# A change to a kernel

A Trainium2 kernel in Tile. Each change is traced through the code before it is run; then its result is given, and at the end why.

## The inputs

From the reference program:

~~~python
D_MODEL = 1024
BATCH = 1
SEQ = 1024
DEPTH = 1
CHUNK = 64
N_MIXERS = 3
N_HEADS = 16
HEAD_DIM = D_MODEL // N_HEADS
Q_BLOCK = 128
SG_CHUNK = 128
SG_WIDTH = D_MODEL
SG_GROUPS = 8
SG_GROUP_DIM = SG_WIDTH // SG_GROUPS
CONV_WIDTH = 31
D_FF = 4 * D_MODEL
N_A = (DEPTH + 2) // N_MIXERS
N_B = (DEPTH + 1) // N_MIXERS
N_C = DEPTH // N_MIXERS
EPS = 1e-6
D_MIX = D_MODEL
D_POOL = D_MIX // 4
POOL_WINDOWS = (2, 4, 8, 16)
N_POOL_GROUPS = len(POOL_WINDOWS)
POOL_GROUP = D_POOL // N_POOL_GROUPS
D_RWKV = D_MIX - D_POOL
HEAD_SIZE = 64
N_RWKV_HEADS = D_RWKV // HEAD_SIZE
D_DECAY_LORA = 64
D_AAA_LORA = 64
D_GATE_LORA = 128
D_RWKV_IN = 3 * D_RWKV + D_DECAY_LORA + D_AAA_LORA + D_GATE_LORA
D_IN = D_POOL + D_RWKV_IN
N_GROUPS = 4
EXPERTS_PER_GROUP = 8
N_EXPERTS = N_GROUPS * EXPERTS_PER_GROUP
TOP_K = 2
D_EXPERT = D_MODEL // 4
ROW_BLOCK = 128
LN_EPS = 1e-5
LNX_EPS = 64e-5
DEEPNORM_ALPHA = (2.0 * DEPTH) ** 0.25
DEEPNORM_BETA = (8.0 * DEPTH) ** -0.25
def setup_inputs(seed=0):
    out = dict(first_inputs(seed))
    for name, value in second_inputs(seed + 1).items():
        if name != "x":
            out[name + "_2"] = value
    return out
def setup_inputs(seed=0):
    import zlib
    import numpy as np
    out = dict(_drawn_inputs(seed))
    spreads = {}
    factors = {'norm_mix': 4.219,
     'fox_q_norm': 5.695,
     'fox_k_norm': 6.257,
     'a0_2': 4.622,
     'k_k_2': 23.644,
     'k_a_2': 3.193,
     'lnx_b_2': 28.92,
     'ln1_b_2': 3.768,
     'router_group_b_2': 4.998,
     'router_expert_b_2': 7.635,
     'ln2_b_2': 5.52,
     'w_up_2': 4.148,
     'lnx_g_2': 3.401}
    for name, (base, spread) in spreads.items():
        noise = np.random.default_rng([zlib.crc32(name.encode()), seed]).standard_normal(out[name].shape)
        drawn = base * np.exp(spread * noise) if base else spread * noise
        out[name] = __import__('jax').numpy.asarray(drawn.astype(out[name].dtype))
    for name, factor in factors.items():
        out[name] = (out[name] * factor).astype(out[name].dtype)
    return out
~~~

## The kernel

This version passes the check below. Parts that the changes do not touch are left out, as marked.

~~~python
from contextlib import ExitStack, nullcontext
import concourse.bass as bass
import concourse.tile as tile
from concourse import mybir
from concourse.masks import make_identity
F = mybir.dt.float32
R = mybir.dt.float32r
I32 = mybir.dt.int32
AF = mybir.ActivationFunctionType
ALU = mybir.AluOpType
AX = mybir.AxisListType
PSUM = bass.MemoryType.PSUM
DRAM = bass.MemoryType.DRAM
P = 128
T = 1024
D = 1024
KT = 8
# ... lines 18 to 38 left out
        self.ident = self.ident_r.bitcast(F)
# ... lines 40 to 61 left out
    def pool(self, name, bufs, space=bass.MemoryType.SB, side=None):
        return self.tc.tile_pool(name=name, bufs=bufs, space=space, side=side, reuse_waits="tile")
    def uid(self, s):
        self.n += 1
        return f"{s}_{self.n}"
# ... lines 67 to 73 left out
        nc.vector.tensor_tensor(lo, raw, hi.bitcast(F), op=ALU.subtract)
        return hi, lo
    PRODUCT_STEPS = 8
    def product_steps(self, ps, w, f0, xh, xl, halves=(0, 1), rows=(0, 1)):
# ... lines 78 to 86 left out
    def product(self, psum, tag, w, f0, xh, xl, halves=(0, 1)):
        ps = [psum.tile([P, HB], F, tag=tag, name=self.uid(tag)) for _ in halves]
        for _ in self.product_steps(ps, w, f0, xh, xl, halves):
# ... lines 90 to 93 left out
        mm(ps, wh, xh, start=start, stop=False)
        mm(ps, wh, xl, start=False, stop=False)
        mm(ps, wl, xh, start=False, stop=stop)
# ... lines 97 to 102 left out
        nc.vector.tensor_tensor(lo, x, hi.bitcast(F), op=ALU.subtract)
    def columns(self, dst, psum, name, rows):
        return self.turned_columns(dst, psum, name, self.column_rows(rows, self.nc.sync), sum(n for _, n in rows))
    def column_rows(self, rows, queue):
        stage = self.wts.tile([P, P], F, name=self.uid("colrow"), tag="colrow", bufs=1)
        at = 0
# ... lines 109 to 114 left out
        ps = psum.tile([P, HB], F, name=self.uid("colps"), tag="sm")
# ... lines 116 to 140 left out
    ps = psum.tile([P, HB], F, tag="sm", name=K.uid("adps"))
# ... lines 142 to 146 left out
def modulated(K, a, xd):
    nc = K.nc
    hi, lo = K.acts
    with ExitStack() as s:
# ... lines 151 to 155 left out
        xs = xpool.tile([P, KT, T], F, name="xs")
# ... lines 157 to 213 left out
        def applied(c):
            for k in range(4 * c, 4 * c + 4):
                for th in range(2):
                    sl = slice(th * HB, (th + 1) * HB)
                    scale, bias = gs[:, k:k + 1], K.mod[:, k:k + 1]
# ... lines 219 to 224 left out
        K.b_ada = cols[:, 8:56]
        norm_mix, K.norm_mlp = cols[:, 56:64], cols[:, 64:72]
        K.gq = K.first.tile([P, 1], F, name="gq")
        nc.vector.tensor_scalar(K.gq, gains[:, 0:1], 0.125, None, op0=ALU.mult)
        K.gk = gains[:, 1:2]
# ... lines 230 to 233 left out
        K.cact = K.first.tile([P, 8], F, name="cact")
        nc.vector.tensor_tensor(K.cact, cols[:, 0:8], e, op=ALU.mult)
        K.mod = K.first.tile([P, 48], F, name="mod")
# ... lines 237 to 248 left out
    K.first = es.enter_context(K.pool("first", 1))
# ... lines 250 to 260 left out
    def add(self, gen, pace=None, lead=0.0):
# ... lines 262 to 279 left out
        while self.streams and not (until is not None and until in self.marks):
# ... lines 281 to 297 left out
def fox(K, a, h, xd, es):
# ... lines 299 to 302 left out
    K.od = K.dram.tile([KT, P, T], F, name="od")
# ... lines 304 to 306 left out
    with ExitStack() as s:
# ... lines 308 to 340 left out
        nc.scalar.activation(fe, fe, AF.Exp, scale=-1.0)
# ... lines 342 to 344 left out
        on = pool.tile([NH, T], F, name="fone", tag="vl", bufs=2)
        nc.vector.memset(on, 1.0)
        nc.vector.tensor_tensor_scan(fz, on, fe, 0.0, op0=ALU.mult, op1=ALU.add)
        nc.vector.tensor_copy(nfr, fz)
        nc.vector.tensor_tensor(fe, fz, nfr.bitcast(F), op=ALU.subtract)
# ... lines 350 to 354 left out
        of = lambda i: ep if i < 2 else cp
# ... lines 356 to 369 left out
        half = [slice(th * HB, (th + 1) * HB) for th in range(2)]
        def projections():
            for p in range(8):
                for j in (1, 0, 2):
                    ps = [pj.tile([P, HB], F, tag="pj", name=K.uid("pj")) for _ in range(2)]
                    it = K.product_steps(ps, w, j * D + p * P, hh, hl)
                    for g in range(K.PRODUCT_STEPS):
                        before = {1: ("values", p - 1, 0), 0: ("values", p - 1, 1), 2: ("operands", p, 1)}[j]
                        yield dict(cost=1.3, need=(before,) if g == 5 and before[1] >= 0 else ())
# ... lines 379 to 381 left out
                        if g in (5, 7):
                            th = (g - 5) // 2
                            nc.scalar.activation(raws[j, p][:, half[th]], ps[th], AF.Copy)
# ... lines 385 to 387 left out
        def norms():
            for p in range(8):
                for j in (1, 0):
                    yield dict(need=(("raw", j, p, 1),))
                    raw = raws[j, p]
                    for th in range(2):
                        sq = pool.tile([P, HB], F, tag="sq", name=K.uid("sq"), bufs=1)
                        sl = pool.tile([P, HB], R, tag="sql", name=K.uid("sql"), bufs=1)
                        nc.scalar.activation(sq, raw[:, half[th]], AF.Square)
                        sh = pool.tile([P, HB], R, tag="sqh", name=K.uid("sqh"), bufs=1)
                        nc.vector.tensor_copy(sh, sq)
                        nc.gpsimd.tensor_tensor(sl, sq, sh.bitcast(F), op=ALU.subtract)
# ... lines 400 to 403 left out
                        row = pool.tile([2, HB], F, tag="row", name=K.uid("row"), bufs=1)
                        nc.scalar.activation(row, ps[:2], AF.Copy)
# ... lines 406 to 413 left out
                    rr = pool.tile([8, HB], R, tag="sqh", name=K.uid("irb"), bufs=1)
# ... lines 415 to 427 left out
        def operands(j, p, raw, e, th):
# ... lines 429 to 432 left out
            bl, bh = (slice(0, 64), slice(64, 128)) if j == 0 else (slice(64, 128), slice(0, 64))
            nc.scalar.activation(A[0:64, sl], src, AF.Copy)
            nc.scalar.activation(B[bh, sl], src, AF.Copy)
            if e == 0:
                own = A[0:64, sl]
            elif j == 0:
                own = B[bh, sl]
            else:
                own = hr[64:128].bitcast(R)
                nc.scalar.activation(own, src, AF.Copy)
            nc.vector.tensor_tensor(B[bl, sl], src, own.bitcast(F), op=ALU.subtract)
        def values():
            for p in range(8):
                for th in range(2):
                    old = ("att", 2 * p - 3)
                    yield dict(cost=0.5, need=(("raw", 2, p, th),) + ((old,) if old[1] >= 0 else ()), after=0.92, bank="sm", hold=1.6)
# ... lines 449 to 455 left out
                    for j in range(4):
                        nc.tensor.transpose(pst[:, j * P:(j + 1) * P], vt[:, th * HB + j * P:th * HB + (j + 1) * P], K.ident)
                    pv4 = pst.rearrange("p (j e d) -> p j e d", j=4, e=2)
                    nc.scalar.activation(vh[:, th * 4:th * 4 + 4, :, 0:64], pv4, AF.Copy)
                    nc.vector.tensor_tensor(vl[:, th * 4:th * 4 + 4], pv4, vh[:, th * 4:th * 4 + 4, :, 0:64].bitcast(F), op=ALU.subtract)
                    W.mark(("values", p, th))
        def maxima():
            for hd in range(NH):
# ... lines 464 to 485 left out
                nc.tensor.transpose(psm[:KT, :P], mm, K.ident)
# ... lines 487 to 491 left out
        def attention():
            late = []
            def scores(hd, th, st):
                i = hd % NB
                t0 = max(st * P, th * HB)
                wd = (th + 1) * HB - t0
                ps = sc.tile([P, HB], F, tag="sc", name=K.uid("sps"))
                diagonal = st * P >= th * HB
                nc.tensor.matmul(ps[:, :wd], kb[i][:, st * P:(st + 1) * P], qb[i][:, t0:t0 + wd], start=True, stop=False)
                nc.tensor.matmul(ps[:, :wd], ka[i][:, st * P:(st + 1) * P], qa[i][:, t0:t0 + wd], start=False, stop=not diagonal)
# ... lines 502 to 504 left out
                nc.scalar.activation(pe[:, :wd], ps[:, :wd], AF.Exp, bias=nlo[:, st, hd:hd + 1])
# ... lines 506 to 508 left out
                eng = nc.vector if st % 3 == 1 else nc.gpsimd
                eng.tensor_tensor(pl[:, :wd], pe[:, :wd], ph[:, :wd].bitcast(F), op=ALU.subtract)
                late.append((hd, th, st, ph, pl, t0 - th * HB, wd))
            def weighted():
                hd, th, st, ph, pl, o0, wd = late.pop(0)
                vh, vl = vals[hd // 2]
                e, ns = hd % 2, 4 * (th + 1)
                if st == 0:
                    box["po"] = pv.tile([P, HB], F, tag="pv", name=K.uid("pv"))
                po = box["po"]
                nc.tensor.matmul(po[:66, o0:o0 + wd], vh[:, st, e], ph[:, :wd], start=st == 0, stop=False)
                nc.tensor.matmul(po[:64, o0:o0 + wd], vl[:, st, e], ph[:, :wd], start=False, stop=False)
                nc.tensor.matmul(po[:66, o0:o0 + wd], vh[:, st, e], pl[:, :wd], start=False, stop=st == ns - 1)
                if st == ns - 1:
                    finish(hd, th, po)
            def finish(hd, th, po):
# ... lines 525 to 527 left out
                nc.scalar.activation(ot, po[:66], AF.Copy)
# ... lines 529 to 534 left out
                nc.sync.dma_start(rb, rden[hd:hd + 1, sl].to_broadcast([64, HB]))
# ... lines 536 to 551 left out
            for hd, th in turns:
                for st in range(4 * (th + 1)):
                    wd = (th + 1) * HB - max(st * P, th * HB)
                    yield dict(cost=wd / 470, need=(("max", hd), ("values", hd // 2, 1)), after=7.22)
                    scores(hd, th, st)
                    if len(late) > LAG:
                        weighted()
            for _ in range(LAG):
# ... lines 560 to 570 left out
        def parts_of_o():
            for p, t0, t1 in [(p, 0, 2) for p in range(7)] + [(7, 0, 1), (7, 1, 2)]:
                yield dict(need=(("o", p, t1 - 1),), after=10.0, gap=1.0)
                sl = slice(t0 * HB, t1 * HB)
# ... lines 575 to 579 left out
        def outs():
            def weights(g, j):
                return [K.weight(wblock(a["fox_w_out"][0], 4 * j, 4, (2 * g + n) * P, P), 4, P) for n in range(2)]
            def steps(ps, wts, j, n, th, qs):
                for q in qs:
# ... lines 585 to 589 left out
            for g in range(4):
                wts = weights(g, 0)
                for n in range(2):
                    for th in range(2):
                        ps = pj.tile([P, HB], F, tag="pj", name=K.uid("fo"))
                        yield from steps(ps, wts, 0, n, th, range(4))
                        yield dict(need=("gate", "x1"))
                        added(ps, 2 * g + n, half[th])
            for th in range(2):
                sl = half[th]
                total = pool.tile([P, HB], F, tag="adacc", name=K.uid("sumsq"), bufs=1)
                for g in range(4):
                    ps = [pj.tile([P, HB], F, tag="pj", name=K.uid("fo")) for _ in range(2)]
                    wts = weights(g, 1)
                    for n, qs in [(n, qs) for qs in ((0, 1, 2), (3,)) for n in range(2)] if (g, th) == (0, 0) else [(0, range(4)), (1, range(4))]:
                        yield from steps(ps[n], wts, 1, n, th, qs)
                        if qs[-1] == 3:
# ... lines 607 to 609 left out
                            sq = total if f == 0 else pool.tile([P, HB], F, tag="sq", name=K.uid("sq"), bufs=1)
                            nc.scalar.activation(sq, x1[f][:, sl], AF.Square)
                            if f > 0:
                                eng = nc.vector if (f, th) == (7, 1) else nc.gpsimd
                                eng.tensor_tensor(total, total, sq, op=ALU.add)
                W.add(second_norm(th, total))
        def second_norm(th, total):
            sl = half[th]
            h_ = pool.tile([P, HB], R, tag="sqh", name=K.uid("sqh"), bufs=1)
# ... lines 619 to 627 left out
            nc.scalar.activation(sd, ps, AF.Sqrt, bias=eps_col, scale=1.0 / D)
            nc.vector.reciprocal(r, sd)
            for k in range(KT):
# ... lines 631 to 637 left out
                else:
                    nc.scalar.activation(t, t, AF.Identity, bias=sh)
                    nc.scalar.activation(hh[k][:, sl], t, AF.Copy)
# ... lines 641 to 649 left out
def mlp(K, a, x, h):
# ... lines 651 to 653 left out
    with ExitStack() as s:
# ... lines 655 to 658 left out
        acc = [pool.tile([P, HB], F, tag="adacc", name=K.uid("adacc"), bufs=2) for _ in range(2)]
        for b in range(8):
            uh = [pool.tile([P, T], R, tag="uh", name=K.uid("uh")) for _ in range(4)]
            ul = [pool.tile([P, T], R, tag="ul", name=K.uid("ul")) for _ in range(4)]
            if b == 1:
                second_columns(K, a, sm)
            for halves in ((0,), (1,)) if b == 0 else ((0, 1),):
                for j in range(4):
                    for th, ps in zip(halves, K.product(pin, "pin", w1, (b * 4 + j) * P, hh, hl, halves)):
                        sl = slice(th * HB, (th + 1) * HB)
# ... lines 669 to 673 left out
                    if halves == (1,):
                        for k in range(4 * (j % 2), 4 * (j % 2) + 4):
                            ada_load(K, a, 5, j // 2, k, acc[j // 2], pool)
            for f in range(8):
# ... lines 678 to 680 left out
                for th in range(2):
                    sl = slice(th * HB, (th + 1) * HB)
# ... lines 683 to 687 left out
def rsqrt(K, pool, x, n, tag):
# ... lines 689 to 694 left out
    for _ in range(3):
# ... lines 696 to 709 left out
def parts(K, pool, x, tag, low, eng=None):
# ... lines 711 to 713 left out
    (eng or K.nc.gpsimd).tensor_tensor(l, x, h.bitcast(F), op=ALU.subtract)
    return h, l
def inv_root(K, pool, psum, sq, scale, bias, g):
    nc = K.nc
    ps = psum.tile([P, HB], F, tag="sm" + g, name=K.uid("irs"))
    if g:
        nc.tensor.matmul(ps[:2], K.bones.bitcast(F), sq, start=True, stop=True)
    else:
        sh, sl = parts(K, pool, sq, "sqh", "ta")
        nc.tensor.matmul(ps[:2], K.bones, sh, start=True, stop=False)
        nc.tensor.matmul(ps[:2], K.bones, sl, start=False, stop=True)
    row = pool.tile([2, HB], F, tag="sq" + g, name=K.uid("irow"), bufs=1)
    nc.scalar.activation(row, ps[:2], AF.Copy)
    c = pool.tile([P, 8], F, tag="irc" + g, name=K.uid("irc"), bufs=2)
    nc.sync.dma_start(c, row.rearrange("e (c n) -> e c n", n=8))
    if bias is None:
        nc.vector.tensor_scalar(c, c, scale, None, op0=ALU.max)
    else:
        nc.vector.tensor_scalar(c, c, scale, bias, op0=ALU.mult, op1=ALU.add)
# ... lines 733 to 736 left out
    rr = pool.tile([4, HB], R, tag="sq" + g + "h", name=K.uid("irb"), bufs=1)
# ... lines 738 to 740 left out
    nc.tensor.matmul(pb, K.sel, rr, start=True, stop=True)
    return pb
def inv_root_soon(K, pool, psum, sq, scale, bias):
    nc = K.nc
    ps = psum.tile([P, HB], F, tag="smd", name=K.uid("irs"))
    for b in range(4):
        nc.tensor.matmul(ps[:, 2 * b:2 * b + 2], sq[:, b * P:(b + 1) * P], K.bones.bitcast(F), start=True, stop=True)
    c = pool.tile([P, 8], F, tag="ircd", name=K.uid("irc"), bufs=2)
    nc.vector.tensor_scalar(c, ps[:, 0:8], scale, bias, op0=ALU.mult, op1=ALU.add)
    r = rsqrt(K, pool, c, 8, "irrd")
    pb = psum.tile([P, HB], F, tag="smd", name=K.uid("irbc"))
    for b in range(4):
        for e in range(2):
            nc.tensor.matmul(pb[64 * e:64 * e + 64, b * P:(b + 1) * P], r[:, 2 * b + e:2 * b + e + 1].to_broadcast([P, 64]), K.ident,
# ... lines 755 to 774 left out
    K.cols2 = mu, omu, hw0, ha0, hka, bka, kk_c, rk_c, lg, lb, psc
class Pools:
    def __init__(self, one, *others):
        self.one, self.others = one, others
    def tile(self, shape, dt, tag, **more):
        pool = next((p for p, tags in self.others if tag in tags), self.one)
        return pool.tile(shape, dt, tag=tag, **more)
def second_mix(K, a, x, xpool_exit):
    nc, tc = K.nc, K.tc
    CH, NC = 64, 8
    NP = 6
    EC = 0.6065306597126334
    w = a["w_in_2"][0]
    x2d = K.dram.tile([KT, P, T], F, name="x2d")
    mixd = K.dram.tile([KT, P, T], F, name="mixd")
    hi, lo = K.acts
    for k in range(KT):
        for hf in range(2):
            sl = slice(hf * HB, (hf + 1) * HB)
            K.split(hi[k][:, sl], lo[k][:, sl], x[k][:, sl])
        nc.gpsimd.dma_start(x2d[k], x[k])
    xpool_exit()
    K.late = K.ctx.enter_context(K.pool("late", 1, side="right"))
    tail = K.front.enter_context(K.pool("rw_tail", 1))
    with ExitStack() as s:
# ... lines 800 to 806 stand in the diff
        ch = s.enter_context(K.pool("rw_ch", 1, PSUM))
        ob = s.enter_context(K.pool("rw_o", 1, PSUM))
        mu, omu, hw0, ha0, hka, bka, kk_c, rk_c, lg, lb, psc = K.cols2
        bones, sel = K.bones, K.sel
        bb = cst.tile([P, P], R, name="bb")
        b0 = pool.tile([P, P], F, tag="NT", name="bb0")
        nc.vector.memset(b0, 0.0)
        nc.vector.memset(b0[0:64, 0:64], 1.0)
        nc.vector.memset(b0[64:128, 64:128], 1.0)
        nc.vector.tensor_copy(bb, b0)
        mask = cst.tile([P, 2, CH], F, name="cmask")
        nc.vector.memset(mask, 1.0)
        for q in range(2):
            for v in range(2):
                m = mask[64 * q:64 * q + 64, v]
                nc.gpsimd.affine_select(out=m, in_=m, pattern=[[1, CH]], compare_op=ALU.is_gt if v == 0 else ALU.is_ge,
                                        fill=0.0, base=0, channel_multiplier=-1)
        eye = cst.tile([P, CH], F, name="eye")
        for q in range(2):
            nc.vector.tensor_copy(eye[64 * q:64 * q + 64], K.ident[64 * q:64 * q + 64, 64 * q:64 * q + 64])
        reset = cst.tile([P, NC, CH], F, name="reset")
# ... lines 828 to 856 left out
        state = cst.tile([P, CH], F, name="state")
        el = cst.tile([P, NC, CH + 1], F, name="el")
        nc.vector.memset(el[:, :, 0:1], 1.0)
        CS = 4 * (16 * CH + 16)
        bd = K.dram.tile([2, NC, CS], F, name="bd")
        invd = [K.dram.tile([2, NC, CS], F, name=f"invd{i}") for i in range(2)]
        zero = pool.tile([P, 2 * NC * CS // P], F, tag="N", name="zero")
# ... lines 864 to 866 left out
        def diag(d, e):
            v = d[e]
            return bass.AP(tensor=v.tensor, offset=v.offset, ap=[[16 * CH + 16, 4 * NC], [CH, 16], [1, 16]])
        def by_rows(d, e):
            return d[e, :, 0:CH * CH].rearrange("c (s t) -> s c t", t=CH)
        def project(f0):
            return K.product(pj, "pj", w, f0, hi, lo)
        def shifted(ft, out):
            for hf, ps in enumerate(project(256 + ft * P)):
                z = out(hf)
                nc.scalar.activation(z, ps, AF.Copy, scale=omu[:, ft:ft + 1])
                nc.vector.scalar_tensor_tensor(z[:, 1:], ps[:, :HB - 1], mu[:, ft:ft + 1], z[:, 1:], op0=ALU.mult, op1=ALU.add)
                if hf == 1:
# ... lines 880 to 882 left out
        def chunked(t_):
            return t_.rearrange("p (c t) -> p c t", c=NC)
        za = cst.tile([P, T], F, name="za")
        shifted(18, lambda hf: za[:, hf * HB:(hf + 1) * HB])
        nc.scalar.activation(za[0:64], za[0:64], AF.Tanh)
        zg = cst.tile([P, T], F, name="zg")
        shifted(19, lambda hf: zg[:, hf * HB:(hf + 1) * HB])
        nc.scalar.activation(zg, zg, AF.Tanh, scale=0.5)
        nc.vector.tensor_scalar(zg, zg, 0.5, 0.5, op0=ALU.mult, op1=ALU.add)
        for j in range(2):
            for hf, ps in enumerate(project(j * P)):
                pb = pool.tile([P, HB + 16], F, tag="Em", name=K.uid("pb"))
                s2 = pool.tile([P, HB + 16], F, tag="N", name=K.uid("pbs"))
                nc.vector.tensor_copy(pb[:, :16], phist[:, j])
                nc.scalar.activation(pb[:, 16:], ps, AF.Copy)
# ... lines 898 to 901 left out
                steps = ((2, 64, 128),) if j == 0 else ((2, 0, 128), (4, 0, 128), (8, 64, 128))
                win = {0: s2, 64: s2}
                cur = s2
                for n_, (sh, p0, p1) in enumerate(steps):
                    nx = pool.tile([P, HB + 16], F, tag=("NT", "N")[n_ % 2], name=K.uid("pbs"))
# ... lines 907 to 912 left out
                for q in (0, 64):
                    r = slice(q, q + 64)
                    nc.vector.scalar_tensor_tensor(df[r], win[q][r, 16:], icol[r, j], pb[r, 16:], op0=ALU.mult, op1=ALU.subtract)
                    if hf == 0:
# ... lines 917 to 920 left out
                po = pool.tile([P, HB], F, tag="y", name=K.uid("yo"))
                nc.scalar.activation(po, pm, AF.Copy, scale=psc[:, j:j + 1])
                nc.sync.dma_start(mixd[j, :, hf * HB:(hf + 1) * HB], po)
        routing_setup(K, pool)
        def removal_key(p, k):
            c1 = slice(p, p + 1)
            sq = pool.tile([P, HB], F, tag="sq", name=K.uid("sq"))
            nc.scalar.activation(sq, k, AF.Square, scale=kk_c[:, c1])
            pb = inv_root(K, pool, sm, sq, 1e-24, None, "")
            kk = pool.tile([P, HB], F, tag="kk", name=K.uid("kk"), bufs=2)
            nc.vector.scalar_tensor_tensor(kk, k, kk_c[:, c1], pb, op0=ALU.mult, op1=ALU.mult)
            return kk
        def unit(p, hf, r, k, v, kk):
            t0 = hf * HB
            tsl = slice(t0, t0 + HB)
            fs = slice(p * P, (p + 1) * P)
            c1 = slice(p, p + 1)
            ps = sm.tile([P, HB], F, tag="sm", name=K.uid("pw"))
            nc.tensor.matmul(ps, wau[0:64, fs], za[0:64, tsl], start=True, stop=True)
            lw = pool.tile([P, HB], F, tag="lw", name=K.uid("lw"))
            nc.scalar.activation(lw, ps, AF.Tanh, bias=hw0[:, c1], scale=0.5)
            nc.vector.tensor_scalar(lw, lw, 1.0, -0.5 * EC, op0=ALU.add, op1=ALU.mult)
            L = pool.tile([P, HB], F, tag="L", name=K.uid("L"))
            nc.vector.tensor_tensor_scan(L, reset.rearrange("p c t -> p (c t)"), lw, 0.0, op0=ALU.mult, op1=ALU.add)
            nc.scalar.activation(el[:, :, 1:], chunked(L), AF.Exp)
            en = L
            nc.scalar.activation(en, L, AF.Exp, scale=-1.0)
            lam = pool.tile([P, NC], F, tag="lam", name=K.uid("lam"), bufs=3)
            nc.vector.tensor_copy(lam, el[:, :, CH])
            ps = sm.tile([P, HB], F, tag="sm", name=K.uid("pa"))
            nc.tensor.matmul(ps, wau[64:128, fs], za[64:128, tsl], start=True, stop=True)
            ta = pool.tile([P, HB], F, tag="ta", name=K.uid("ta"))
            nc.scalar.activation(ta, ps, AF.Tanh, bias=ha0[:, c1], scale=0.5)
# ... lines 954 to 960 stand in the diff
            nc.vector.scalar_tensor_tensor(ta, ta, 1.0, kk, op0=ALU.add, op1=ALU.mult)
            for e in range(2):
                q = slice(64 * e, 64 * e + 64)
                nc.vector.scalar_tensor_tensor(bk[q, :, e], chunked(ta[q]), 0.5, chunked(en[q]), op0=ALU.mult, op1=ALU.mult)
                nc.vector.tensor_tensor(bk[q, :, 1 - e], chunked(kn[q]), chunked(en[q]), op=ALU.mult)
            nc.vector.scalar_tensor_tensor(kn, r, rk_c[:, c1], kn, op0=ALU.mult, op1=ALU.mult)
            bh, bl = parts(K, pool, kn, "boh", "ta")
            ps = sm.tile([P, HB], F, tag="sm", name=K.uid("pbo"))
            nc.tensor.matmul(ps, bb, bh, start=True, stop=False)
            nc.tensor.matmul(ps, bb, bl, start=False, stop=True)
# ... lines 971 to 984 stand in the diff
            for g in range(2):
                ps = st.tile([P, 4, P], F, tag="st", name=K.uid("tps"))
                for c in range(4):
                    nc.tensor.transpose(ps[:, c], bk[:, 4 * g + c].rearrange("p a t -> p (a t)"), K.ident)
                nc.scalar.activation(tk[:, 4 * g:4 * g + 4].rearrange("p c e t -> p c (e t)"), ps, AF.Copy)
            UV = [pool.tile([P, NC, CH], F, tag=f"UV{e}", name=K.uid("UV"), bufs=2) for e in range(2)]
            ps = st.tile([P, NC, CH], F, tag="st", name=K.uid("vps"))
            halves = [(slice(64 * e, 64 * e + 64), slice(64 - 64 * e, 128 - 64 * e)) for e in range(2)]
            for c in range(NC):
                for q, o in halves:
# ... lines 995 to 1000 stand in the diff
                nc.sync.dma_start(Bi[32 * e:32 * e + 32], diag(bd, e))
            Ti = pool.tile([64, 16, 16], F, tag="Ti", name=K.uid("Ti"))
            tmp = pool.tile([64, 8, 8, 8], F, tag="Tm", name=K.uid("Tm"))
            M = pool.tile([64, 8, 8], F, tag="TM", name=K.uid("TM"))
            nc.vector.memset(Ti, 0.0)
            nc.vector.memset(Ti.rearrange("p a b -> p (a b)")[:, 0:256:17], 1.0)
            def two(x, r0, r1, c0, c1):
                v = x[:, 0:8, 0:8]
                v = bass.AP(tensor=v.tensor, offset=v.offset, ap=[v.ap[0], [8 * 16 + 8, 2], v.ap[1], v.ap[2]])
                return v[:, :, r0:r1, c0:c1]
            for t in range(1, 8):
                m = tmp.rearrange("p a b c -> p (a b) c")[:, 0:2 * t, 0:t].rearrange("p (v c) s -> p v c s", v=2)
                nc.vector.tensor_tensor(m, two(Ti, 0, t, 0, t).rearrange("p v s c -> p v c s"),
                                        two(Bi, 0, t, t, t + 1).rearrange("p v s o -> p v o s").to_broadcast([64, 2, t, t]), op=ALU.mult)
                nc.vector.tensor_reduce(two(Ti, t, t + 1, 0, t).rearrange("p v o c -> p v (o c)"), m, AX.X, ALU.add)
            full = [64, 8, 8, 8]
            nc.vector.tensor_tensor(tmp, Ti[:, 0:8, 0:8].rearrange("p s c -> p c s").unsqueeze(1).to_broadcast(full),
                                    Bi[:, 0:8, 8:16].rearrange("p s u -> p u s").unsqueeze(2).to_broadcast(full), op=ALU.mult)
            nc.vector.tensor_reduce(M, tmp, AX.X, ALU.add)
            nc.vector.tensor_tensor(tmp, M.rearrange("p u c -> p c u").unsqueeze(1).to_broadcast(full),
                                    Ti[:, 8:16, 8:16].unsqueeze(2).to_broadcast(full), op=ALU.mult)
# ... lines 1022 to 1024 left out
            Dm = pool.tile([P, NC, CH], F, tag="Dm", name=K.uid("Dm"))
            Em = pool.tile([P, NC, CH], F, tag="Em", name=K.uid("Em"))
# ... lines 1027 to 1030 left out
            def prod(name, lhs, rhs):
                ps = st.tile([P, NC, CH], F, tag="pr", name=K.uid(name))
                for c in range(NC):
                    for e in range(2):
                        q = slice(64 * e, 64 * e + 64)
                        nc.tensor.matmul(ps[q, c], lhs(q, c, e), rhs(q, c, e), start=True, stop=True)
                return ps
            def mat(tag):
                return pool.tile([P, NC, CH], F, tag=tag, name=K.uid(tag))
            B = lambda q, c, e: S[q, e, c, 0:CH]
            of = lambda m: (lambda q, c, e: m[q, c])
            NT = mat("NT")
            nc.gpsimd.tensor_tensor(NT, eye.unsqueeze(1).to_broadcast([P, NC, CH]), Dm, op=ALU.subtract)
            ps = prod("pNT", B, of(Dm))
            nc.vector.tensor_tensor(NT, ps, NT, op=ALU.add)
            X = Em
            for n_ in range(3):
                ps = prod("pX", of(NT), of(X))
# ... lines 1049 to 1088 stand in the diff
            ps = sm.tile([P, HB], F, tag="smd", name=K.uid("pmu"))
            nc.tensor.matmul(ps, bb, yh, start=True, stop=False)
            nc.tensor.matmul(ps, bb, yl, start=False, stop=True)
            nc.vector.scalar_tensor_tensor(y, ps, -1.0 / 64, y, op0=ALU.mult, op1=ALU.add)
            sq = pool.tile([P, HB], F, tag="sqd", name=K.uid("sq"))
            nc.scalar.activation(sq, y, AF.Square)
            end = p == NP - 1 and hf == 1
            if end:
                pg = sm.tile([P, HB], F, tag="sm", name=K.uid("pg"))
                nc.tensor.matmul(pg, gup[:, fs], zg[:, tsl], start=True, stop=True)
                pb = inv_root_soon(K, pool, sm, sq, 1.0 / 64, 64e-5)
            else:
                pb = inv_root(K, pool, sm, sq, 1.0 / 64, 64e-5, "d")
            nc.vector.scalar_tensor_tensor(y, y, lg[:, c1], pb, op0=ALU.mult, op1=ALU.mult)
            nc.vector.scalar_tensor_tensor(y, y, lb[:, c1], bv, op0=ALU.add, op1=ALU.add)
# ... lines 1104 to 1107 left out
            if p == NP - 1 and hf == 1:
                return parts(K, pool, y, "sqdh", "sqd", nc.vector)
# ... lines 1110 to 1112 left out
        for p in range(NP):
            z = {}
            for n_, ft in (("zk", 6 + p), ("zr", p), ("zv", 12 + p)):
                def out(hf, n_=n_):
                    z[n_, hf] = pool.tile([P, HB], F, tag=n_, name=K.uid(n_), bufs=2)
                    return z[n_, hf]
                shifted(ft, out)
                if n_ == "zk":
                    kk = [removal_key(p, z["zk", hf]) for hf in range(2)]
            for hf in range(2):
                last = unit(p, hf, z["zr", hf], z["zk", hf], z["zv", hf], kk[hf])
        bufs = {"zk": 2, "zr": 2, "zv": 2, "kk": 2}
        tile = lambda tag: tail.tile([P, HB], F, tag=tag, name=K.uid("o" + tag), bufs=bufs.get(tag, 1))
        vs = [[tile(t) for t in two] for two in (("zk", "zr"), ("zv", "kk"), ("zk", "zr"), ("zv", "kk"), ("lw", "L"))]
        vs += [None] + vs[:2]
        consts = tile("N")
        aident = consts[:, HB - P:]
        nc.vector.tensor_scalar(aident, K.ident, 2.0 ** 0.25, None, op0=ALU.mult)
        output_weights(K, a)
        for tt in range(KT // 2):
            output_part(K, pj, "pj", x2d, mixd, aident, tt, vs[tt], lambda c, ps: nc.scalar.activation(vs[tt][c], ps, AF.Copy))
    gains = [[tile(t) for t in two] for two in (("ta", "boh"), ("sq", "sqh"))]
    return output_mix(K, a, x2d, mixd, last, vs, aident, consts, gains)
def output_weights(K, a):
    wh, wl = K.acts
    for k in range(KT):
        for c in range(2):
            sl = slice(c * HB, (c + 1) * HB)
# ... lines 1141 to 1143 left out
def output_part(K, psum, tag, x2d, mixd, aident, tt, xs, use, last=()):
    nc = K.nc
    wh, wl = K.acts
    tsl = slice(tt * P, (tt + 1) * P)
# ... lines 1148 to 1152 left out
    for c in range(2):
        sl = slice(c * HB, (c + 1) * HB)
        xk = xs[c].rearrange("p (k t) -> p k t", k=4)
        nc.sync.dma_start(xk, x2d[4 * c:4 * c + 4, :, tsl].rearrange("k p t -> p k t"))
        ps = psum.tile([P, HB], F, tag=tag, name=K.uid("opart"))
        for k, (mh, ml) in enumerate(m):
# ... lines 1159 to 1163 left out
def output_mix(K, a, x2d, mixd, last, vs, aident, m, gains):
    nc = K.nc
    ex = Experts(K, a)
    with ExitStack() as s:
# ... lines 1168 to 1181 left out
        nc.sync.dma_start(rb[:, 0:4], a["router_group_b_2"].to_broadcast([P, 4]))
        nc.sync.dma_start(rb[:, 4:36], a["router_expert_b_2"].to_broadcast([P, 32]))
        for n, to in zip(("ln1_g_2", "ln1_b_2"), gains):
            for c in range(2):
                nc.sync.dma_start(to[c], a[n][:, c * HB:(c + 1) * HB].to_broadcast([P, HB]))
        gain, bias = gains
        for n_, tt in enumerate((4, 0, 1, 2, 3, 5, 6, 7)):
            tsl = slice(tt * P, (tt + 1) * P)
            v = vs[tt]
            at = slice(tt % 4 * P, (tt % 4 + 1) * P)
            mh, ml = (x[:, at] for x in last[tt // 4])
            stats = pool.tile([P, 2, 6], F, tag="lns", name=K.uid("lns"), bufs=2)
            if tt < KT // 2:
                src = v
                for c in range(2):
                    sl = slice(c * HB, (c + 1) * HB)
# ... lines 1198 to 1208 left out
            mean, scale, shift = normalize(K, pool, stats, tt < KT // 2)
            for c in range(2):
                sl = slice(c * HB, (c + 1) * HB)
                if tt < KT // 2:
                    nc.scalar.activation(v[c], v[c], AF.Identity, bias=shift, scale=scale)
                    nc.vector.tensor_tensor(v[c], v[c], gain[c], op=ALU.mult)
                    nc.vector.tensor_tensor(v[c], v[c], bias[c], op=ALU.add)
                else:
                    nc.vector.scalar_tensor_tensor(v[c], src[c], mean, gain[c], op0=ALU.subtract, op1=ALU.mult)
                    nc.vector.scalar_tensor_tensor(v[c], v[c], scale, bias[c], op0=ALU.mult, op1=ALU.add)
# ... lines 1219 to 1222 left out
            for g in range(2):
                pt = ht.tile([P, 4, P], F, tag="ht", name=K.uid("ht"))
                for q in range(4):
                    nc.tensor.transpose(pt[:, q], v[g][:, q * P:(q + 1) * P], K.ident)
                h_ = pool.tile([P, 4, P], F, tag=f"h{g}", name=K.uid("hT"), bufs=1)
                nc.scalar.activation(h_, pt, AF.Copy)
# ... lines 1229 to 1245 left out
def routing_setup(K, pool):
    nc = K.nc
    c = K.late
    K.hd = K.dram.tile([T + P, D], F, name="hd")
    K.acc = K.dram.tile([T + P, D], F, name="acc")
    K.logits = c.tile([P, KT, 36], F, name="logits")
    K.assign = c.tile([P, 4 + KT + 1, 32], R, name="assign")
    nc.vector.tensor_scalar(K.assign[:, 4], K.ones[:, 0:32], 0.0, None, op0=ALU.mult)
    u = pool.tile([P, P], F, tag="N", name="before0")
    nc.vector.memset(u, 1.0)
    nc.gpsimd.affine_select(out=u, in_=u, pattern=[[1, P]], compare_op=ALU.is_gt, fill=0.0, base=0, channel_multiplier=-1)
    K.before = c.tile([P, P], R, name="before")
    nc.vector.tensor_copy(K.before, u)
    K.rev = c.tile([P, 8], F, name="rev")
    nc.gpsimd.iota(K.rev, pattern=[[-1, 8]], base=8, channel_multiplier=0, allow_small_or_imprecise_dtypes=True)
    K.iota = c.tile([P, P], F, name="iota")
    nc.gpsimd.iota(K.iota, pattern=[[1, P]], base=0, channel_multiplier=0, allow_small_or_imprecise_dtypes=True)
    K.spare = c.tile([P, 1], F, name="spare")
    nc.gpsimd.iota(K.spare, pattern=[[0, 1]], base=T + 1, channel_multiplier=1, allow_small_or_imprecise_dtypes=True)
    K.slots = c.tile([P, 32, 2], F, name="slots")
    K.sent = c.tile([P, KT, 2, 3], F, name="sent")
    fill = pool.tile([P, HB], F, tag="NT", name="fill")
# ... lines 1268 to 1271 left out
def route(K, pool, psum, t0, t1, tag, tags):
# ... lines 1273 to 1276 left out
    at = [0]
# ... lines 1278 to 1289 left out
    def wide(ap, k):
        return ap.unsqueeze(2).to_broadcast([P, G, k])
    def first_max(x, k):
# ... lines 1293 to 1295 left out
        nc.vector.tensor_tensor(o, x, wide(m, k), op=ALU.is_equal)
        nc.vector.tensor_tensor(o, o, K.rev[:, 8 - k:].unsqueeze(1).to_broadcast([P, G, k]), op=ALU.mult)
        m2 = t(G)
        nc.vector.tensor_reduce(m2, o, AX.X, ALU.max)
        nc.vector.tensor_tensor(o, o, wide(m2, k), op=ALU.is_equal)
# ... lines 1301 to 1304 left out
    nc.vector.tensor_tensor(ge, gl, wide(gm, 4), op=ALU.subtract)
# ... lines 1306 to 1310 left out
    nc.vector.tensor_tensor(em, elg.rearrange("p t (g e) -> p t g e", g=4), og.unsqueeze(3).to_broadcast([P, G, 4, 8]), op=ALU.mult)
# ... lines 1312 to 1328 left out
    for o in (o1, o2):
        a = t(G, 4, 8)
        nc.vector.tensor_tensor(a, og.unsqueeze(3).to_broadcast([P, G, 4, 8]), o.unsqueeze(2).to_broadcast([P, G, 4, 8]), op=ALU.mult)
# ... lines 1332 to 1334 left out
    for j in range(G):
        before = 4 + t0 + j
        nc.vector.tensor_tensor(K.assign[:, before + 1], K.assign[:, before].bitcast(F), new[:, j].bitcast(F), op=ALU.add)
    ps = psum.tile([P, HB], F, tag=tag, name=K.uid("pos"))
    nc.tensor.matmul(ps[:, :G * 32], K.before, new.rearrange("p t e -> p (t e)"), start=True, stop=False)
# ... lines 1340 to 1342 left out
    n = [t(G) for _ in range(2)]
    at_k = t(G, 32)
    for k in range(2):
# ... lines 1346 to 1348 left out
        nc.vector.tensor_tensor(rows, A[k].unsqueeze(3).to_broadcast([P, G, 32, 2]),
                                sent[:, :, k, 0:2].unsqueeze(2).to_broadcast([P, G, 32, 2]), op=ALU.mult)
# ... lines 1351 to 1359 left out
    def places():
        for k in range(2):
            nc.vector.tensor_tensor(at_k, A[k], K.iota[:, 0:32].unsqueeze(1).to_broadcast([P, G, 32]), op=ALU.mult)
# ... lines 1363 to 1369 left out
    nc.vector.tensor_scalar(m, rows, 0.0, K.spare, op0=ALU.is_equal, op1=ALU.mult)
    nc.vector.scalar_tensor_tensor(m, rows, -1.0, m, op0=ALU.add, op1=ALU.add)
    ids = pool.tile([P, n], I32, name=K.uid("ids"))
    K.listed = nc.vector.tensor_copy(ids, m).ins
# ... lines 1374 to 1378 left out
        self.K = K
        self.w = [a[n][0] for n in ("exp_gate_2", "exp_up_2", "exp_down_2")]
        self.pool = K.ctx.enter_context(K.pool("mo_raw", self.RAW, side="right"))
        self.more = None
# ... lines 1383 to 1395 left out
def experts(K, a, ex, out):
    nc, tc = K.nc, K.tc
    with ExitStack() as s:
        cst = s.enter_context(K.pool("mo_c", 1))
        ex.more = s.enter_context(K.pool("mo_more", ex.MORE))
# ... lines 1401 to 1405 left out
        def parts_of(raws, u, on_pool=False, down_on_pool=True):
            h = wp.tile([P, 2048], R, tag="hi", name=K.uid("mhi"))
            l = wp.tile([P, 2048], R, tag="lo", name=K.uid("mlo"))
            for m in range(2):
# ... lines 1410 to 1415 left out
                nc.scalar.activation(view(h), src, AF.Copy)
# ... lines 1417 to 1423 left out
        def turned_rows(xg):
# ... lines 1425 to 1427 left out
            for g in range(2):
                ps = tp.tile([P, 4, P], F, tag="tp", name=K.uid("xtp"))
                for q in range(4):
                    nc.tensor.transpose(ps[:, q], xv[:, 4 * g + q], K.ident)
                nc.scalar.activation(xh[:, 4 * g:4 * g + 4], ps, AF.Copy)
                nc.vector.tensor_tensor(xl[:, 4 * g:4 * g + 4], ps, xh[:, 4 * g:4 * g + 4].bitcast(F), op=ALU.subtract)
            return xh, xl
        def gate_up(x, units):
            xh, xl = x
            ps = gu.tile([P, HB], F, tag="gu", name=K.uid("gu"))
            for u in range(2):
                h, l = units[u]
                for k in range(4):
                    q, sl = 4 * u + k, slice(k * HB, (k + 1) * HB)
# ... lines 1442 to 1451 left out
        def turned_hidden(sg):
            pt = tp.tile([P, 4, P], F, tag="tp", name=K.uid("htp"))
            sv = sg.rearrange("s (p k) -> s k p", k=2)
            for q in range(2):
                nc.tensor.transpose(pt[:, q], sv[:, q], K.ident)
            hh = pool.tile([P, 2, P], R, tag="hh", name=K.uid("hh"))
            hl = pool.tile([P, 2, P], R, tag="hl", name=K.uid("hl"))
            nc.scalar.activation(hh, pt[:, 0:2], AF.Copy)
            nc.vector.tensor_tensor(hl, pt[:, 0:2], hh.bitcast(F), op=ALU.subtract)
            return hh, hl
        def down(hid, unit, tok, wgt):
# ... lines 1463 to 1465 left out
            for f in range(2):
                ps = yp.tile([P, HB], F, tag="y", name=K.uid("yps"))
                for q in range(2):
                    sl = slice(q * D + f * HB, q * D + (f + 1) * HB)
# ... lines 1470 to 1472 left out
                nc.scalar.activation(y[:, f * HB:(f + 1) * HB], ps, AF.Copy, scale=wgt)
# ... lines 1474 to 1519 left out
        for n, tag in (("ln2_g_2", "xh"), ("ln2_b_2", "xl")):
            gains.append(pool.tile([P, D], F, tag=tag, name=n))
            nc.sync.dma_start(gains[-1], a[n].to_broadcast([P, D]))
# ... lines 1523 to 1525 left out
        v = [ex.pool.tile([P, 2048], F, tag="raw", name=K.uid("v"))[:, :D] for _ in range(KT - 1)]
# ... lines 1527 to 1532 left out
        for n0, n1 in ((0, 1), (1, 3), (3, 5), (5, 6), (6, 8)):
# ... lines 1534 to 1547 left out
            for tt in range(n0, n1):
                scale = r_[:, tt - n0:tt - n0 + 1]
# ... lines 1550 to 1562 left out
    ps = psum.tile([P, HB], F, tag="tp", name="cnt")
# ... lines 1564 to 1592 left out
    row = cst.tile([1, 64], I32, name="ov_row")
    nc.sync.dma_start(row, rd.rearrange("(o j) v -> o (j v)", o=1))
    places = cst.tile([P, P], F, name="ov_places")
    nc.vector.tensor_scalar(places, K.iota, 32.0, None, op0=ALU.mult)
# ... lines 1597 to 1601 left out
        ps = psum.tile([P, HB], F, tag="tp", name="ov_list")
        here = cst.tile([P, P], F, name="ov_here")
        nc.vector.tensor_scalar(here, places, base.bitcast(F), None, op0=ALU.add)
# ... lines 1605 to 1610 left out
        one = lambda w: w[bass.ds(e, 1)].rearrange("o r f -> (o r) f")
# ... lines 1612 to 1618 left out
        K = Core(ctx, tc)
# ... lines 1620 to 1638 left out
~~~

## The check

Each version is built for the chip and then run in the instruction-level simulator with its race detector on. The run must end, and the outputs must be finite and agree with the reference within bounds. A version can fail by a data race, a semaphore race, a deadlock, NaN or inf, wrong values, a read of memory that it has not written, or a refusal by the build. The simulator fills memory that was never written with NaN and refuses most reads of bytes that still belong to an earlier tile. Tile gives a tile its slot at its first write; tiles of one tag take their slots in the order in which the code first writes them, while other ready work may be reordered; a deadlock over slots is found when the kernel is built.

## Change 1, to the kernel above

~~~diff
--- before.py
+++ after.py
@@ -800,7 +800,7 @@
         cst = s.enter_context(K.pool("rw_c", 1))
         rest = s.enter_context(K.pool("rw", 1))
         wide = s.enter_context(K.pool("rw_ar", 1, side="right"))
-        pool = Pools(rest, (tail, ("zk", "zr", "zv", "kk", "lw", "L", "ta", "boh", "sq", "sqh", "N", "sqd", "sqdh")), (wide, ("ar", "bk")))
+        pool = Pools(rest, (tail, ("zk", "zr", "zv", "kk", "lw", "L", "ta", "boh", "sq", "sqh", "N", "sqd", "sqdh")), (wide, ("ar", "bk", "ax")))
         pj = s.enter_context(K.pool("rw_pj", 2, PSUM))
         sm = s.enter_context(K.pool("rw_sm", 1, PSUM))
         st = s.enter_context(K.pool("rw_st", 1, PSUM))
@@ -954,7 +954,7 @@
             kn = pool.tile([P, HB], F, tag="lw", name=K.uid("kn"))
             nc.scalar.activation(kn, ta, AF.Identity, bias=bka[:, c1], scale=hka[:, c1])
             nc.vector.tensor_tensor(kn, kn, k, op=ALU.mult)
-            ar = pool.tile([P, NC, 2, CH], F, tag="ar", name=K.uid("ar"), bufs=3)
+            ar = pool.tile([P, NC, 2, CH], F, tag="ar", name=K.uid("ar"), bufs=2)
             bk = pool.tile([P, NC, 2, CH], F, tag="bk", name=K.uid("bk"), bufs=1)
             nc.vector.scalar_tensor_tensor(ar[:, :, 0], chunked(kk), -1.0, el[:, :, 0:CH], op0=ALU.mult, op1=ALU.mult)
             nc.vector.tensor_tensor(ar[:, :, 1], chunked(r), el[:, :, 1:], op=ALU.mult)
@@ -971,14 +971,13 @@
             bv = pool.tile([P, HB], F, tag="bv", name=K.uid("bv"), bufs=3)
             nc.vector.tensor_tensor(bv, ps, v, op=ALU.mult)
             S = pool.tile([P, 2, NC, P], F, tag="S", name=K.uid("S"), bufs=2)
-            for g in range(2):
-                two_ps = [st.tile([P, 4, P], F, tag=t_, name=K.uid("sps")) for t_ in ("st", "pr")]
-                for c in range(4):
-                    for e, ps in enumerate(two_ps):
-                        q = slice(64 * e, 64 * e + 64)
+            for e in range(2):
+                q = slice(64 * e, 64 * e + 64)
+                for g in range(2):
+                    ps = st.tile([P, 4, P], F, tag=("st", "pr")[g], name=K.uid("sps"))
+                    for c in range(4):
                         nc.tensor.matmul(ps[:, c], bk[q, 4 * g + c].rearrange("p a t -> p (a t)"),
                                          ar[q, 4 * g + c].rearrange("p a t -> p (a t)"), start=True, stop=True)
-                for e, ps in enumerate(two_ps):
                     nc.vector.tensor_tensor(S[:, e, 4 * g:4 * g + 4], ps,
                                             mask.rearrange("p v t -> p (v t)").unsqueeze(1).to_broadcast([P, 4, P]), op=ALU.mult)
             tk = pool.tile([P, NC, 2, CH], F, tag="tk", name=K.uid("tk"), bufs=2)
@@ -995,6 +994,18 @@
                     nc.tensor.matmul(ps[o, c], v[q, c * CH:(c + 1) * CH], K.ident[q, q], start=True, stop=True)
             for e, (q, o) in enumerate(halves):
                 nc.scalar.activation(UV[e][o], ps[o], AF.Copy)
+            av = pool.tile([P, NC, 2, CH], F, tag="ax", name=K.uid("av"))
+            ps = st.tile([P, NC, CH], F, tag="st", name=K.uid("atp"))
+            for c in range(NC):
+                for q, _ in halves:
+                    nc.tensor.matmul(ps[q, c], ar[q, c, 0], K.ident[q, q], start=True, stop=True)
+            nc.scalar.activation(av[:, :, 0], ps, AF.Copy)
+            ps = st.tile([P, NC, CH], F, tag="pr", name=K.uid("xvp"))
+            for c in range(NC):
+                for e, (q, o) in enumerate(halves):
+                    nc.tensor.matmul(ps[q, c], S[o, e, c, 0:CH], UV[e][o, c], start=True, stop=True)
+            nc.scalar.activation(av[:, :, 1], ps, AF.Copy)
+            nc.scalar.activation(ar[:, :, 0], eye.unsqueeze(1).to_broadcast([P, NC, CH]), AF.Copy)
             Bi = pool.tile([64, 16, 16], F, tag="Bi", name=K.uid("Bi"))
             for e in range(2):
                 nc.sync.dma_start(by_rows(bd, e), S[64 * e:64 * e + 64, e, :, 0:CH])
@@ -1049,40 +1060,54 @@
                 X = mat("Dm") if n_ < 2 else mat("Y")
                 nc.vector.tensor_tensor(X, ps, Em, op=ALU.add)
             Y = X
+            Wm = mat("NT")
+            for g in range(2):
+                ps = st.tile([P, 4, 2, CH], F, tag=("st", "pr")[g], name=K.uid("wzp"))
+                for c in range(4):
+                    for q, _ in halves:
+                        nc.tensor.matmul(ps[q, c].rearrange("p a t -> p (a t)"), Y[q, 4 * g + c],
+                                         av[q, 4 * g + c].rearrange("p a t -> p (a t)"), start=True, stop=True)
+                nc.scalar.activation(Wm[:, 4 * g:4 * g + 4], ps[:, :, 0], AF.Copy)
+                for e, (q, _) in enumerate(halves):
+                    nc.scalar.activation(UV[e][q, 4 * g:4 * g + 4], ps[q, :, 1], AF.Copy)
+            GR = pool.tile([P, NC, 2, CH], F, tag="ax", name=K.uid("GR"))
+            for g in range(2):
+                ps = st.tile([P, 4, 2, CH], F, tag=("st", "pr")[g], name=K.uid("grp"))
+                for c in range(4):
+                    for e, (q, _) in enumerate(halves):
+                        nc.tensor.matmul(ps[q, c, 0], Wm[q, 4 * g + c], tk[q, 4 * g + c, e], start=True, stop=True)
+                for c in range(4):
+                    for e, (q, _) in enumerate(halves):
+                        nc.tensor.matmul(ps[q, c, 1], Wm[q, 4 * g + c], S[q, e, 4 * g + c, CH:], start=True, stop=True)
+                nc.vector.tensor_tensor(GR[:, 4 * g:4 * g + 4], ps, ar[:, 4 * g:4 * g + 4], op=ALU.add)
             po = ob.tile([P, NC, CH], F, tag="ob", name=K.uid("ob"))
-            qs = [slice(0, 64), slice(64, 128)]
-            for e in range(2):
-                nc.scalar.activation(S[qs[e], e, :, 0:CH], ar[qs[e], :, 0], AF.Copy)
-                if hf == 0:
-                    nc.vector.memset(UV[e][qs[e], 0], 0.0)
+            fresh = lambda c: c == 0 and hf == 0
+            steps = range(NC if hf == 0 else NC - 1)
+            ps = st.tile([P, NC, CH], F, tag="st", name=K.uid("hps"))
+            for c in steps:
+                for e, (q, _) in enumerate(halves):
+                    nc.tensor.matmul(ps[q, c], tk[:, c, e], UV[e][:, c], start=True, stop=True)
+            H = mat("Y")
+            n = len(steps)
+            nc.vector.tensor_tensor(H[:, 0:n], ps[:, 0:n], lam[:, 0:n].unsqueeze(2).to_broadcast([P, n, CH]), op=ALU.mult)
+            for c in range(NC):
+                for e, (q, _) in enumerate(halves):
+                    nc.tensor.matmul(po[q, c], UV[e][:, c], S[:, e, c, CH:], start=c == 0, stop=False)
+            ST = pool.tile([P, NC - 1, CH], F, tag="ST", name=K.uid("ST"))
+            before = lambda q, c: ST[q, c - 1] if c else state[q]
+            pc = ch.tile([P, NC, CH], F, tag="ch", name=K.uid("ch"))
+            for c in steps:
+                after = ST[:, c] if c < NC - 1 else state
+                if fresh(c):
+                    nc.vector.tensor_copy(after, H[:, c])
                 else:
-                    nc.vector.tensor_copy(UV[e][qs[e], 0], state[qs[e]])
+                    for q, _ in halves:
+                        nc.tensor.matmul(pc[q, c], GR[q, c, 0], before(q, c), start=True, stop=True)
+                    nc.vector.scalar_tensor_tensor(after, pc[:, c], lam[:, c:c + 1], H[:, c], op0=ALU.mult, op1=ALU.add)
             for c in range(NC):
-                pc = ch.tile([P, 3, CH], F, tag="ch", name=K.uid("ch"))
-                for e in range(2):
-                    nc.tensor.matmul(pc[qs[e], 0], S[:, e, c, 0:CH], UV[e][:, c], start=True, stop=True)
-                for e in range(2):
-                    nc.tensor.matmul(po[qs[e], c], UV[e][qs[e], c], ar[qs[e], c, 1], start=True, stop=False)
-                keep = c < NC - 1 or hf == 0
-                xs = pool.tile([P, CH], F, tag="xs", name=K.uid("xs"), bufs=2)
-                nc.scalar.activation(xs, pc[:, 0], AF.Copy)
-                for e in range(2):
-                    nc.tensor.matmul(pc[qs[e], 1], Y[qs[e], c], xs[qs[e]], start=True, stop=True)
-                if keep:
-                    for e in range(2):
-                        nc.tensor.matmul(pc[qs[e], 2], K.ident[qs[e], qs[e]], UV[e][qs[e], c], start=True, stop=False)
-                for e in range(2):
-                    nc.scalar.activation(UV[e][qs[e], c], pc[qs[e], 1], AF.Copy)
-                if keep:
-                    for e in range(2):
-                        nc.tensor.matmul(pc[qs[e], 2], tk[:, c, e], UV[e][:, c], start=False, stop=True)
-                for e in range(2):
-                    nc.tensor.matmul(po[qs[e], c], UV[e][:, c], S[:, e, c, CH:], start=False, stop=True)
-                if c < NC - 1:
-                    for e in range(2):
-                        nc.scalar.activation(UV[e][qs[e], c + 1], pc[qs[e], 2], AF.Copy, scale=lam[qs[e], c:c + 1])
-                elif keep:
-                    nc.vector.tensor_scalar(state, pc[:, 2], lam[:, c:c + 1], None, op0=ALU.mult)
+                if not fresh(c):
+                    for q, _ in halves:
+                        nc.tensor.matmul(po[q, c], before(q, c), GR[q, c, 1], start=False, stop=c == NC - 1)
             y = pool.tile([P, HB], F, tag="y", name=K.uid("y"))
             nc.scalar.activation(y, po.rearrange("p c t -> p (c t)"), AF.Copy)
             yh, yl = parts(K, pool, y, "sqdh", "sqd")
~~~

### Trace

1. The diff, hunk by hunk.
- Hunk 1: tag "ax" joins the `wide` pool.
- Hunk 2: `ar` drops from 3 slots to 2.
- Hunk 3: the `S` loops become e outer, g inner, with PSUM tag "st" for g=0 and "pr" for g=1.
- Hunk 4: new `av` (tag "ax"), two PSUM products ("st", "pr"), and `ar[:, :, 0]` overwritten with `eye`.
- Hunk 5: the chunk recurrence is rewritten with `Wm` ("NT"), `GR` ("ax"), `H` ("Y"), `ST`; `pc` becomes [P, 8, 64]; the flags on `po` change; `xs` and the `memset` of `UV` go.

2. Space. `ar` and "ax" are 8·2·64·4 = 4096 bytes per partition; `wide` loses one and gains one if its default of 1 slot holds, since `av` passes no `bufs`. `ST` adds 7·64·4 = 1792 bytes to `rest`; `xs` frees 512. The net is +1280; the total cannot be formed from the printed lines. In PSUM, `pc` is 8·64·4 = 2048 bytes, one bank as before after padding. [P,4,2,64] is also 2048. No bank is added.

3. Single-slot tags: can a new tile wait on its own input?
- `GR` takes "ax" from `av`. The last read of `av` is the `wzp` matmul for g=1, before the first write of `GR`; the next unit's `av` waits on the last `po` matmul, which needs nothing from that unit.
- `Wm` takes "NT" from `NT`, whose last printed reader is `prod("pX", ...)` at n_=2, which produces `Y` before `Wm` is written.
- `H` takes "Y" from `Y`, last read in `wzp`; `H` depends on `UV`, which follows `wzp`.
- "st" runs `sps` (twice), `tps` (twice), `vps`, `atp`, `wzp`, `grp`, `hps`, each evacuated before the next is written.
- With 2 slots, `ar` of unit n+2 waits on the `GR` add of unit n, an earlier unit.
No cycle forms.

4. First reads. `xvp` reads `UV[e][o, c]`, written by `nc.scalar.activation(UV[e][o], ps[o], AF.Copy)`. `hps` reads all of `UV[e][:, c]`; the q half is written for g=0,1 in `wzp`. `state` is read at hf=1, c=0, and written at hf=0, c=7 (`after = ... state`). `ST[q, c-1]` for c=1..7 is written at steps 0..6 in both halves. `H[:, 0:7]` covers `steps` at hf=1. `pc[:, 0]` is skipped when `fresh`. Every read has a writer.

5. The arithmetic, head e. A matmul gives lhsT.T @ rhs. From `bk[q, :, e]` = b and `bk[q, :, 1 - e]` = k, rows q of `S[:, e]` hold b products, rows o hold k products; columns 0:64 pair with a, 64: with r. The old code computed U = Y.T(a.T s + S_ka.T V), output = s.T r + UV.T S_r, s' = lam(s + tk.T UV).
New: `av` = [a.T, S_ka.T V]; `Wm` = Y.T a.T; `UV[q]` = U0 = Y.T S_ka.T V, so U = Wm s + U0. `tk[q, c, e]` is b.T for head e: index e selects partitions 64e.. of `bk`, and rows q are the block written at index e. `GR[..,0]` = Wm.T b.T + I, whose transpose on s gives s + b Wm s. `H` = lam·tk.T[U0; V]. `GR[..,1]` = Wm.T S_br + r. The terms match, and the fresh chunk has s = 0. `eye` overwrites `ar[:, :, 0]` only after `atp` reads it, in code order on a tracked tile.

6. Flags on `po`. The Trainium skill, PSUM — Partial Sum Buffer, states that a starting matmul clears the written-bits of its whole bank on the quadrants it writes, and that later matmuls overwrite where the bit is clear and add where it is set. At c=0, e=0 clears quadrants 0-1 and e=1 clears quadrants 2-3. Chunks c=1..7 with `start=False` overwrite their own 64 columns. The second loop adds onto set bits: c=1..7 at hf=0, c=0..7 at hf=1. No later start touches `po`. The sums are right.

7. Row tiles and banks. The same page states that two TensorE writes from different row tiles of one tiling mode into one bank and quadrant collide and need software synchronisation, while different quadrants are independent. The row tile follows the start partition of the operands.
- `atp`, `wzp`, `grp`, `pc`, second `po` loop: operands on q, output on q. Rows 0:64 write quadrants 0-1 only, rows 64:128 quadrants 2-3 only.
- `xvp`: operands on o, output on q; e=0 uses rows 64:128 into quadrants 0-1, e=1 the reverse. Each quadrant has one row tile within the tile.
- `hps` and the first `po` loop use all 128 rows.
- The second `po` loop follows full-row matmuls with 64-row ones; these differ in tiling mode, so they are not two row tiles of one tiling mode.
Within a tile, no quadrant receives both 64-row tiles.

8. Hunk 3 in detail. Old: rows 0:64 wrote "st", rows 64:128 wrote "pr". New: (e0,g0) "st", (e0,g1) "pr", (e1,g0) "st", (e1,g1) "pr", each writing all 128 partitions. Does row tile 64 collide with row tile 0 in "st"? Each (e,g) is a new tile with one row tile. The (e1,g0) tile gets the slot only after the masked `tensor_tensor` has read the (e0,g0) tile, and that read waits for its matmuls. The evacuation closes it. The same holds for `vps` → `atp` and `xvp` → `prod`.

9. `pc` as one bank. Step c+1's matmul reads `ST[q, c]`, written by the `scalar_tensor_tensor` that reads `pc[:, c]`. So TensorE writes column block c+1 only after VectorE's read of block c. At hf=0, step 0 has no matmul; step 1 reads `ST[q, 0]`; step 7 writes `state`. Each `start=True` clears bits only, and no group is open.

10. Operands. The adds into `GR` and `H` and the step update each have one PSUM input. `H[:, c]` and `lam[:, c:c + 1]` both start at partition 0. The `wzp` evacuations are all ScalarE, on one bank for each g. Outputs are fp32. At hf=1 `state` is read and not rewritten; the next write belongs to the next unit and follows those reads on the tracked tile.

11. Weighing. No deadlock, unwritten read or bank conflict follows from the printed lines, and the algebra equals the old recurrence up to fp32 rounding from regrouping. The riskiest new access is the accumulation into `po` with one start for eight chunks; `start=c == 0` on both halves closes it, as those are the first matmuls in their quadrants. The residual risks are the 1280 added bytes, a check on `start=False` groups, and rounding. The version is expected to pass.

Verdict before the run: it passes the check (chance of passing: 77 in 100).

### Result

The version passed the check. It also gave the right result on a Trainium2 chip.

## Why change 1 passed

A near version failed with a data race:

~~~text
PsumBankConflict: PSUM bank conflict (core 0): PE WRITE(axp_2878_13785) and the earlier PE WRITE(axp_2878_13785) both use PSUM bank 4, partitions 0-31, and nothing orders them: the earlier instruction is PE instruction #6928 and engine PE is only synchronized with PE instructions through #6914. PSUM collision: two Tensor Engine matmuls from different row tiles (stationary operands at SBUF partitions 0 and 64, tiling mode 64x64) write the same PSUM bank quadrant (partitions 0-63 and 0-63) without ordering. The PE array runs different row tiles of one tiling mode concurrently; on trn2 this is NRT error 1004 (PSUM_COLLISION) at 4 or more fp32 columns per matmul and silently wrong sums at 1-2 co [cut]
~~~

From that version to this one (the hunks that bear on the fault; one other is left out):

~~~diff
--- before.py
+++ after.py
@@ -996,13 +996,14 @@
                 nc.scalar.activation(UV[e][o], ps[o], AF.Copy)
             av = pool.tile([P, NC, 2, CH], F, tag="ax", name=K.uid("av"))
-            for g in range(2):
-                ps = st.tile([P, 4, 2, CH], F, tag=("st", "pr")[g], name=K.uid("axp"))
-                for c in range(4):
-                    for q, _ in halves:
-                        nc.tensor.matmul(ps[q, c, 0], ar[q, 4 * g + c, 0], K.ident[q, q], start=True, stop=True)
-                for c in range(4):
-                    for e, (q, o) in enumerate(halves):
-                        nc.tensor.matmul(ps[q, c, 1], S[o, e, 4 * g + c, 0:CH], UV[e][o, 4 * g + c], start=True, stop=True)
-                nc.scalar.activation(av[:, 4 * g:4 * g + 4], ps, AF.Copy)
+            ps = st.tile([P, NC, CH], F, tag="st", name=K.uid("atp"))
+            for c in range(NC):
+                for q, _ in halves:
+                    nc.tensor.matmul(ps[q, c], ar[q, c, 0], K.ident[q, q], start=True, stop=True)
+            nc.scalar.activation(av[:, :, 0], ps, AF.Copy)
+            ps = st.tile([P, NC, CH], F, tag="pr", name=K.uid("xvp"))
+            for c in range(NC):
+                for e, (q, o) in enumerate(halves):
+                    nc.tensor.matmul(ps[q, c], S[o, e, c, 0:CH], UV[e][o, c], start=True, stop=True)
+            nc.scalar.activation(av[:, :, 1], ps, AF.Copy)
             nc.scalar.activation(ar[:, :, 0], eye.unsqueeze(1).to_broadcast([P, NC, CH]), AF.Copy)
             Bi = pool.tile([64, 16, 16], F, tag="Bi", name=K.uid("Bi"))
~~~

The most exposed place was the PSUM staging of `av`. The Trainium skill, PSUM — Partial Sum Buffer, states that TensorE writes from different row tiles of one tiling mode into one bank and quadrant collide unless software orders them.

The near version put both products into one `axp` tile. `nc.tensor.matmul(ps[q, c, 0], ar[q, 4 * g + c, 0], K.ident[q, q], ...)` has operands on q, and `nc.tensor.matmul(ps[q, c, 1], S[o, e, 4 * g + c, 0:CH], UV[e][o, 4 * g + c], ...)` has operands on o, both with output on q. Output partitions 0-63 thus received row tiles 0 and 64 in one bank. The message names exactly this: two writes to `axp_2878_13785`, stationary operands at partitions 0 and 64, bank 4. It agrees with the page.

The passing version splits them: `atp` on tag "st", `xvp` on tag "pr". In `atp`, partitions 0-63 get row tile 0 only and 64-127 row tile 64 only; in `xvp` the reverse. Each quadrant of each tile sees one row tile. Where a slot changes row tile, as from `vps` to `atp` on "st", the new tile takes the slot after `nc.scalar.activation(UV[e][o], ps[o], AF.Copy)`, which waits for the earlier matmuls. The chip run gave the right result as well.

The trace in hindsight. The forecast was right. Step 7 decided it, mapping operand partitions to output quadrants for `atp` and `xvp`; step 8 closed the slot reuse through the evacuations. One wording is false: step 10 counts the write of `H` among the adds, but it is a multiply by `lam` (`op=ALU.mult`); its point, one PSUM input, holds. Step 11 named `po` as the riskiest access, whereas the failure that a run shows lies in the staging of `av`. Step 2 left the space total unformed, and step 3 spoke only of the last printed reader of `NT`, although every line from `NT = mat("NT")` to `Wm = mat("NT")` is printed. Step 7's claim about full-row and 64-row matmuls into `po` was an inference. The result settles the three open doubts: the 1280 added bytes fit, the check accepts the `start=False` groups, and rounding stays within bounds.

To carry over. When a change packs several 64-row matmuls into one PSUM tile, list for each the start partition of its operands and of its output. No quadrant of one bank may receive two row tiles of one tiling mode unless a wait on the earlier matmuls or an explicit drain stands between them.
